# A change to a kernel

A Trainium2 kernel in Tile. Each change is traced through the code before it is run; then its result is given, and at the end why.

## The inputs

From the reference program:

~~~python
D_MODEL = 1024
BATCH = 1
SEQ = 1024
DEPTH = 1
GRID_W = 64
CTX_LEN = 256
HEAD_DIM = 64
NA_HEADS = 8
NA_WIDTH = NA_HEADS * HEAD_DIM
NA_WIN_H = 8
NA_WIN_W = 16
HY_WIDTH = D_MODEL // 2
HY_ORDER = 2
HY_SHORT = 3
HY_EMB = 33
HY_BANDS = (HY_EMB - 1) // 2
HY_FFN = 64
HY_FAST_DECAY = 0.3
HY_SLOW_DECAY = 1.5
HY_TARGET = 1e-2
HY_FILTER_SCALE = 0.008
HY_PROJ = (HY_ORDER + 1) * HY_WIDTH
FFN_HIDDEN = -(-(8 * D_MODEL) // (3 * 256)) * 256
N_MOD = 6
ROPE_THETA = 10000.0
RMS_EPS = 1e-6
NEG_INF = -1e30
IN_SPLITS = (NA_WIDTH, 2 * NA_WIDTH, 3 * NA_WIDTH, 3 * NA_WIDTH + HY_WIDTH,
             3 * NA_WIDTH + 2 * HY_WIDTH, 3 * NA_WIDTH + HY_PROJ, 3 * NA_WIDTH + HY_PROJ + D_MODEL)
IN_WIDTH = 3 * NA_WIDTH + HY_PROJ + 2 * D_MODEL
kernel_name = 'hybrid_na_hyena_dit_block'
_drawn_inputs = setup_inputs
def setup_inputs(seed: int = 0) -> dict:
    key = jax.random.key(seed)
    ks = jax.random.split(key, 32)
    f32 = jnp.float32
    def nrm(k, shape, scale):
        return jax.random.normal(k, shape, f32) * scale
    return {
        'x': nrm(ks[0], (BATCH, SEQ, D_MODEL), 1.0),
        'c': nrm(ks[1], (BATCH, D_MODEL), 1.0),
        'ctx': nrm(ks[2], (BATCH, CTX_LEN, D_MODEL), 1.0),
        'c_ctx': nrm(ks[3], (D_MODEL,), 1.0),
        'w_ada': nrm(ks[4], (DEPTH, D_MODEL, N_MOD * D_MODEL), D_MODEL ** -0.5),
        'b_ada': nrm(ks[5], (DEPTH, N_MOD * D_MODEL), 0.02),
        'norm1_g': 1.0 + nrm(ks[6], (DEPTH, D_MODEL), 0.02),
        'norm2_g': 1.0 + nrm(ks[7], (DEPTH, D_MODEL), 0.02),
        'w_in': nrm(ks[8], (DEPTH, D_MODEL, IN_WIDTH), D_MODEL ** -0.5),
        'na_rpb': nrm(ks[9], (DEPTH, NA_HEADS, 2 * NA_WIN_H - 1, 2 * NA_WIN_W - 1), 0.1),
        'hy_conv_w': nrm(ks[10], (DEPTH, HY_SHORT, HY_PROJ), HY_SHORT ** -0.5),
        'hy_conv_b': nrm(ks[11], (DEPTH, HY_PROJ), 0.02),
        'hy_ffn_w1': nrm(ks[12], (DEPTH, HY_EMB, HY_FFN), HY_EMB ** -0.5),
        'hy_ffn_b1': nrm(ks[13], (DEPTH, HY_FFN), 0.1),
        'hy_ffn_w2': nrm(ks[14], (DEPTH, HY_FFN, HY_FFN), HY_FFN ** -0.5),
        'hy_ffn_b2': nrm(ks[15], (DEPTH, HY_FFN), 0.1),
        'hy_sin_freq': 1.0 + nrm(ks[16], (DEPTH, HY_FFN), 0.05),
        'hy_ffn_w3': nrm(ks[17], (DEPTH, HY_FFN, 2 * HY_ORDER * HY_WIDTH), HY_FILTER_SCALE),
        'hy_bias': nrm(ks[18], (DEPTH, HY_ORDER, HY_WIDTH), 0.2),
        'w_na_o': nrm(ks[19], (DEPTH, NA_WIDTH, D_MODEL), NA_WIDTH ** -0.5),
        'w_hy_o': nrm(ks[20], (DEPTH, HY_WIDTH, D_MODEL), HY_WIDTH ** -0.5),
        'w_out': nrm(ks[21], (DEPTH, D_MODEL, D_MODEL), D_MODEL ** -0.5),
        'ffn_w1': nrm(ks[22], (DEPTH, D_MODEL, FFN_HIDDEN), D_MODEL ** -0.5),
        'ffn_w3': nrm(ks[23], (DEPTH, D_MODEL, FFN_HIDDEN), D_MODEL ** -0.5),
        'ffn_w2': nrm(ks[24], (DEPTH, FFN_HIDDEN, D_MODEL), FFN_HIDDEN ** -0.5),
        'final_g': 1.0 + nrm(ks[25], (D_MODEL,), 0.02),
    }
def setup_inputs(seed=0):
    import zlib
    import numpy as np
    out = dict(_drawn_inputs(seed))
    spreads = {}
    factors = {'norm1_g': 3.081, 'norm2_g': 6.051, 'na_rpb': 8.0, 'final_g': 2.835}
    for name, (base, spread) in spreads.items():
        noise = np.random.default_rng([zlib.crc32(name.encode()), seed]).standard_normal(out[name].shape)
        drawn = base * np.exp(spread * noise) if base else spread * noise
        out[name] = __import__('jax').numpy.asarray(drawn.astype(out[name].dtype))
    for name, factor in factors.items():
        out[name] = (out[name] * factor).astype(out[name].dtype)
    return out
~~~

## The kernel

This version passes the check below. Parts that the changes do not touch are left out, as marked.

~~~python
import math
from contextlib import ExitStack
import numpy as np
import concourse.bass as bass
import concourse.tile as tile
from concourse import mybir
from concourse.masks import make_identity
F32 = mybir.dt.float32
F32R = mybir.dt.float32r
AF = mybir.ActivationFunctionType
ALU = mybir.AluOpType
AX = mybir.AxisListType
PSUM = bass.MemoryType.PSUM
DRAM = bass.MemoryType.DRAM
P = 128
D = 1024
T = 1024
TC = 256
NH = 22
SIDE = 460
EPS = 1e-6
NEG = -1e30
CLASSES = ((0, 7), (4, 3), (2, 5), (6, 1))
S2 = math.sqrt(0.5)
RPB_FRONT = 144
RPB_LEN = 784
CBASE = (0, 8, 24, 32)
COFF = (15, 7, 7, -1)
TWO_PI = 2.0 * math.pi
C1 = 6.28125
C2 = TWO_PI - C1
MAGIC = 12582912.0
PI_LO = float(np.nextafter(np.float32(math.pi), np.float32(0)))
if PI_LO > math.pi:
    PI_LO = float(np.nextafter(np.float32(PI_LO), np.float32(0)))
def _constants():
# ... lines 37 to 42 left out
    for ci, ks in enumerate(CLASSES):
        for j, kk in enumerate(ks):
# ... lines 45 to 51 left out
    L = T
# ... lines 53 to 64 left out
    both = np.stack([dec, drev], 1).reshape(4, 2, P, 2, 2, 256)
# ... lines 66 to 78 left out
def _layout(i):
    A = lambda n: np.asarray(i[n])
    C = np.ascontiguousarray
# ... lines 82 to 93 left out
    for rb in range(2):
        for cb in range(4):
# ... lines 96 to 105 left out
    for j in range(2):
        r = slice(64 * j, 64 * j + 64)
        mlp[33 * j:33 * j + 33, r] = A("hy_ffn_w1")[0]
        mlp[r, P + 64 * j:P + 64 * j + 64] = A("hy_ffn_w2")[0]
        for n, k in enumerate(("hy_ffn_b1", "hy_ffn_b2", "hy_sin_freq")):
            mlp[r, 2 * P + n] = A(k)[0]
    out["mlp"] = mlp
# ... lines 113 to 119 left out
    out["w2"] = C(A("ffn_w2")[0].reshape(NH, P, D))
    out["fg"] = C(A("final_g")[None])
    return out
def _merged(*gens):
    live = [[g, n, 0] for g, n in gens]
    while live:
        live.sort(key=lambda e: (e[2] + 0.5) / e[1])
        e = live[0]
        try:
            n = next(e[0])
        except StopIteration:
            live.remove(e)
            continue
        n = 1 if n is None else n
        e[2] += n
        yield n
def _merge(*gens):
    for _ in _merged(*gens):
        pass
class Block:
    def __init__(self, tc, a, out, dump=None):
        self.tc, self.nc, self.a, self.out = tc, tc.nc, a, out
        self.ready = {}
    def split(self, hi, lo, src):
        self.nc.scalar.copy(hi, src)
        self.nc.vector.tensor_sub(lo, src, hi.bitcast(F32))
    def weights(self, pool, src, n=D, tag="w"):
        nc = self.nc
        raw = pool.tile([P, D], F32, tag=tag + "r", name=tag + "r")[:, :n]
        nc.sync.dma_start(raw, src)
        hi = pool.tile([P, D], F32R, tag=tag + "h", name=tag + "h")[:, :n]
        lo = pool.tile([P, D], F32R, tag=tag + "l", name=tag + "l")[:, :n]
        self.split(hi, lo, raw)
        return hi, lo
    def gemm(self, ps, w, x, nk, width=512, pos=0):
        nc = self.nc
        (wh, wl), (xh, xl) = w, x
        n = 3 * nk
        i = 0
        for k in range(nk):
            for ww, xx in ((wl, xh), (wh, xl), (wh, xh)):
                nc.tensor.matmul(ps, ww[:, k * P:(k + 1) * P], xx[:, k, pos:pos + width],
                                 start=(i == 0), stop=(i == n - 1))
                i += 1
    def setup(self, pool):
        nc, a = self.nc, self.a
        self.ident = pool.tile([P, P], F32, name="ident")
        make_identity(nc, self.ident)
        self.ones = pool.tile([P, P], F32, name="ones")
        nc.vector.memset(self.ones, 1.0)
        self.eps = pool.tile([P, 1], F32, name="eps")
        nc.vector.memset(self.eps, EPS)
        cc = pool.tile([P, 8, 2], F32, name="cc")
        nc.sync.dma_start(cc, a["cc"])
        self.cs = pool.tile([P, 48], F32, name="cs")
        nc.vector.memset(self.cs[:, 16:], 0.0)
        nc.scalar.activation(self.cs[:, 0:16], cc.rearrange("p k w -> p (k w)"), AF.Silu)
        self.ng = pool.tile([P, 2, 8], F32, name="ng")
        self.bcol = pool.tile([P, 2, 8], F32, name="bcol")
        self.cw = pool.tile([P, 12, 4], F32, name="cw")
        self.mod1 = pool.tile([P, 2, 2, 8], F32, name="mod1")
        self.mod2 = pool.tile([P, 2, 8], F32, name="mod2")
    def ada_early(self, pool, psf, ps):
        nc = self.nc
        b = pool.tile([P, 512], F32, tag="htmp", name="msb", bufs=3)
        nc.scalar.copy(b[:, 0:256], ps[:, 0:256])
        nc.vector.tensor_copy(b[:, 256:512], ps[:, 256:512])
        pt = psf.tile([P, 512], F32, tag="f", name="ada_t")
        for j in range(4):
            nc.tensor.transpose(pt[:, j * P:(j + 1) * P], b[:, j * P:(j + 1) * P], self.ident)
        v = pt.rearrange("p (k s j w) -> p s w j k", k=4, s=2, j=2)
        cols = lambda t: t.rearrange("p (j k) -> p j k", j=2)
        for w in range(2):
# ... lines 193 to 196 left out
    def rstd(self, pool, ssq, n, tag):
        nc = self.nc
        std = pool.tile([P, n], F32, tag=tag + "s", name=tag + "s")
        nc.scalar.activation(std, ssq, AF.Sqrt, bias=self.eps, scale=1.0 / D)
        r = pool.tile([P, n], F32, tag=tag, name=tag)
        nc.vector.reciprocal(r, std)
        return r
    def modulated(self, pool, psf, xs, n, mod, hi, lo):
        nc = self.nc
        for k in range(8):
            pt = psf.tile([P, 512], F32, tag="f", name="hT_ps")
            for j in range(n):
                nc.tensor.transpose(pt[:, j * P:(j + 1) * P], xs[j][:, k * P:(k + 1) * P], self.ident)
            h = pool.tile([P, 512], F32, tag="htmp", name="htmp", bufs=3)
# ... lines 211 to 217 left out
    def hidden(self, pool, wpool, mp, hid, w3, hT, hcT, psf):
        nc, a = self.nc, self.a
        xs = []
        ssq = pool.tile([P, 10], F32, name="ssq1")
        ps = psf.tile([P, 512], F32, tag="f", name="ada_ps")
        def load(j):
            x = pool.tile([P, D], F32, tag="x", name="x", bufs=8)
            nc.sync.dma_start(x, a["x"][j * P:(j + 1) * P, :] if j < 8 else a["ctx"][(j - 8) * P:(j - 7) * P, :])
            xs.append(x)
        def normed(j0, n, tag):
            for j in range(j0, j0 + n):
                junk = pool.tile([P, D], F32, tag="junk", name="junk", bufs=1)
                sq = nc.scalar.activation(junk, xs[j], AF.Square, accum_out=ssq[:, j:j + 1])
                if j0:
                    self.tc.keep_in_program_order(sq)
            r = self.rstd(pool, ssq[:, j0:j0 + n], n, tag)
            for j in range(n):
                nc.vector.tensor_scalar_mul(xs[j0 + j], xs[j0 + j], r[:, j:j + 1])
# ... lines 236 to 239 left out
        for k in range(8):
            w = pool.tile([P, 2048], F32, tag="wada", name="wada", bufs=3)
# ... lines 242 to 265 left out
    def filter_hidden(self, pool, hid, psf):
        nc, a = self.nc, self.a
        m = pool.tile([P, 2 * P + 3], F32, name="mlp")
        nc.scalar.dma_start(m, a["mlp"])
        z = pool.tile([P, T], F32, name="feat")
        nc.scalar.dma_start(z[0:66], a["feat"])
        w1, w2, col = m[0:66, 0:P], m[:, P:2 * P], m[:, 2 * P:]
        for w, src, b, dst in ((w1, z[0:66], 0, z), (w2, z, 1, hid)):
            arg = pool.tile([P, T], F32, tag="farg", name="farg", bufs=1)
            kf = pool.tile([P, T], F32, tag="fkf", name="fkf", bufs=1)
            for h in range(2):
                sl = slice(h * 512, (h + 1) * 512)
                ps = psf.tile([P, 512], F32, tag="f", name="mlp_ps")
# ... lines 279 to 287 left out
    def filters(self, pool, psf, hid, w3):
        nc, a = self.nc, self.a
        for hf in range(2):
            for o in range(2):
                v = [pool.tile([P, 4, 2, 256], F32, tag="v8", name="fv") for _ in range(2)]
                c0 = o * 512 + hf * 256
                for n2 in range(0, 8, 2):
                    for j in range(2):
                        dec = pool.tile([P, 512], F32, tag="dec", name="dec", bufs=2)
                        nc.sync.dma_start(dec, a["decay"][hf, n2 // 2, j])
                        ps = psf.tile([P, 512], F32, tag="f", name="filt_ps")
# ... lines 299 to 306 left out
                b = pool.tile([1, 256], F32, tag="hb", name="hb", bufs=1)
# ... lines 308 to 310 left out
                x = pool.tile([P, 4, 2, 256], F32, tag="v8", name="fx")
# ... lines 312 to 318 left out
                for ci in range(5):
                    if ci:
                        for j, us in enumerate(spectra()):
                            k = pool.tile([P, 512], F32, tag="ks", name="ks", bufs=3)
# ... lines 323 to 327 left out
    def forward(self, pool, psf, wp, wm):
        nc = self.nc
        bs = {}
        def level2(kappa, w):
            be = math.pi * (2 * kappa + 1) / 8
            t, g = math.tan(be), math.cos(be)
            x = pool.tile([P, 2, 2, 256], F32, tag="t4", name="x2")
            nc.vector.scalar_tensor_tensor(x[:, :, 0, :], w[:, 2:4, 1, :], t, w[:, 2:4, 0, :], op0=ALU.mult, op1=ALU.add)
            nc.vector.scalar_tensor_tensor(x[:, :, 1, :], w[:, 2:4, 0, :], -t, w[:, 2:4, 1, :], op0=ALU.mult, op1=ALU.add)
            fl = lambda u: u.rearrange("p a b c -> p (a b c)")
            for k, sg in ((kappa, g), (kappa + 4, -g)):
                b = pool.tile([P, 2, 2, 256], F32, tag="b", name="b", bufs=4)
                nc.vector.scalar_tensor_tensor(fl(b), fl(x), sg, fl(w[:, 0:2]), op0=ALU.mult, op1=ALU.add)
                bs[k] = b
        classes = list(range(4))
        queue = []
        def parts():
# ... lines 345 to 351 left out
            x = pool.tile([P, 2, 256], F32, tag="t2", name="x3", bufs=2)
            nc.vector.scalar_tensor_tensor(x[:, 0], b[:, 1, 1], t, b[:, 1, 0], op0=ALU.mult, op1=ALU.add)
            nc.vector.scalar_tensor_tensor(x[:, 1], b[:, 1, 0], -t, b[:, 1, 1], op0=ALU.mult, op1=ALU.add)
            m = pool.tile([P, 2, 3, P], F32, tag="mat", name="matf")
            nc.sync.dma_start(m, self.a["dft_f"][ci])
            for j in range(2):
                av = pool.tile([P, 2, 256], F32, tag="a", name="a")
                nc.vector.scalar_tensor_tensor(av, x, -g if j else g, b[:, 0], op0=ALU.mult, op1=ALU.add)
                queue.append((m[:, j], av))
        def spectra():
            for _ in range(2):
                yield self.dft(psf, *queue.pop(0))
        return parts, spectra
    def dft(self, psf, m, v):
        nc = self.nc
        ps = psf.tile([P, 512], F32, tag="f", name="dft_ps")
        nc.tensor.matmul(ps, m[:, 0], v.rearrange("p a b -> p (a b)"), start=True, stop=False)
        nc.tensor.matmul(ps[:, 0:256], m[:, 1], v[:, 1], start=False, stop=False)
        nc.tensor.matmul(ps[:, 256:512], m[:, 2], v[:, 0], start=False, stop=True)
        return ps
    def conv(self, pool, psf, psg, o, hf):
        nc = self.nc
        fl = lambda t: t.rearrange("p a b c -> p (a b c)")
        u = pool.tile([P, 8, 256], F32, tag="v8", name="u")
        nc.sync.dma_start(u, self.zd[o][hf])
        wp = pool.tile([P, 4, 2, 256], F32, tag="v8", name="wp")
        wm = pool.tile([P, 4, 2, 256], F32, tag="v8", name="wm")
# ... lines 379 to 384 left out
        def product(ci, us):
            m = pool.tile([P, 2, 3, P], F32, tag="mat", name="mati")
            nc.sync.dma_start(m, self.a["dft_i"][ci])
            ys = []
            for j in range(2):
                ks = pool.tile([P, 2, 256], F32, tag="k", name="k")
                nc.sync.dma_start(ks, self.spec[o][hf][ci][j])
                uv = us[j].rearrange("p (a b) -> p a b", a=2)
                t1 = pool.tile([P, 2, 256], F32, tag="t1", name="t1", bufs=1)
                t2 = pool.tile([P, 2, 256], F32, tag="t1b", name="t2", bufs=1)
                nc.vector.tensor_tensor(t1, uv, ks[:, 0:1, :].broadcast_to((P, 2, 256)), op=ALU.mult)
                nc.vector.tensor_tensor(t2, uv, ks[:, 1:2, :].broadcast_to((P, 2, 256)), op=ALU.mult)
                y = pool.tile([P, 2, 256], F32, tag="y", name="y")
# ... lines 398 to 401 left out
        def inverse(ys):
            pb = [self.dft(psf, *y) for y in ys]
            bp = pool.tile([P, 512], F32, tag="bp", name="bp")
            nc.scalar.copy(bp, pb[1])
            return pb[0], bp
        def combine(ci, pb, bp):
            k = CLASSES[ci][0]
            e = pool.tile([P, 2, 2, 256], F32, tag="b", name="e", bufs=4)
# ... lines 410 to 412 left out
            d = pool.tile([P, 2, 256], F32, tag="t2", name="d3", bufs=2)
# ... lines 414 to 417 left out
            if ci % 2:
                kap = k - 4
                (ea, ca), (eb, cb) = es.pop(kap), es.pop(k)
                w = pool.tile([P, 4, 2, 256], F32, tag="v8", name="wk")
                d = pool.tile([P, 2, 2, 256], F32, tag="t4", name="d2")
# ... lines 423 to 450 left out
        hx = pool.tile([P, 8, 256], F32, tag="v8", name="hx")
        nc.sync.dma_start(hx, self.hxd[o][hf])
        (w0, c0), (w2, c2) = wk[0], wk[2]
        y = pool.tile([P, 8, 256], F32, tag="v8", name="yo")
# ... lines 455 to 467 left out
        for c in range(2):
            st = self.stg.tile([P, T], F32, tag="o", name="yhT")
            for h in range(2):
                ps = psg.tile([P, 512], F32, tag="c", name="yh_ps", bufs=1)
# ... lines 472 to 476 left out
    def tokens(self, psg, src, n, dst):
        nc = self.nc
        for h in range((n + 3) // 4):
            m = min(4, n - 4 * h)
            ps = psg.tile([P, 512], F32, tag="c", name="tm_ps", bufs=1)
            for j in range(m):
                nc.tensor.transpose(ps[:, j * P:(j + 1) * P], src[:, (4 * h + j) * P:(4 * h + j + 1) * P], self.ident)
            st = self.stg.tile([P, 4, P], F32, tag="tm", name="tm")
            nc.scalar.copy(st[:, :m].rearrange("p a b -> p (a b)"), ps[:, :m * P])
            nc.gpsimd.dma_start(dst[:, 4 * h:4 * h + m], st[:, :m])
    def project(self, groups, wpool, psg, hT, hcT, between):
        nc = self.nc
        chunks = [f for g in groups for f in g]
        turn = []
        def half(f, w, st, ps, h):
            sl = slice(h * 512, (h + 1) * 512)
            pt = psg.tile([P, 512], F32, tag="g", name="in_ps")
# ... lines 494 to 500 left out
            elif f < 24:
                c0, c1, c2, cb = (self.cw[:, f - 12, n:n + 1] for n in range(4))
                nc.scalar.activation(st[:, sl], pt, AF.Identity, bias=cb, scale=c1)
                def tap(d0, d1, src, c):
                    nc.vector.scalar_tensor_tensor(st[:, d0:d1], src, c, st[:, d0:d1], op0=ALU.mult, op1=ALU.add)
                with self.tc.high_priority():
                    if h == 0:
                        edge = self.stg.tile([P, 1], F32, tag="edge", name="edge")
# ... lines 509 to 511 left out
                        tap(0, 511, ps[0][:, 1:512], c2)
                    else:
                        tap(512, 513, ps[1], c0)
                        tap(513, T, ps[2][:, 0:511], c0)
                        tap(511, T - 1, ps[2], c2)
            else:
                nc.scalar.activation(st[:, sl], pt, AF.Sigmoid)
        def finish(f, w, st):
            if 4 <= f < 12:
                pc = psg.tile([P, 512], F32, tag="c", name="ctx_ps", bufs=1)
                self.gemm(pc[:, 0:TC], w, hcT, 8, TC)
            for t in turn:
                self.tokens(psg, *t)
            turn.clear()
            if f < 8:
                nc.gpsimd.dma_start(self.qkd[f], st)
            elif f < 12:
                turn.append((st, 8, self.vd.rearrange("(n p) c -> p n c", p=P)[:, :, (f - 8) * P:(f - 7) * P]))
            elif f < 24:
                g, cc = (f - 12) // 4, f % 4
                turn.append((st, 8, (self.zd[0] if g == 0 else self.hxd[g - 1])[cc // 2][:, :, (cc % 2) * P:(cc % 2 + 1) * P]))
            else:
                nc.gpsimd.dma_start(self.gd[f - 24], st)
            if 4 <= f < 12:
                sc = self.stc.tile([P, TC], F32, tag="oc", name="projc")
                nc.scalar.copy(sc, pc[:, 0:TC])
                if f < 8:
                    nc.gpsimd.dma_start(self.kcd[f - 4], sc)
                else:
                    turn.append((sc, 2, self.vcd.rearrange("(n p) c -> p n c", p=P)[:, :, (f - 8) * P:(f - 7) * P]))
        for group in groups:
            ws = [self.ready.pop(f) for f in group]
            i = chunks.index(group[-1]) + 1
            if i < len(chunks) and chunks[i] not in self.ready:
                with self.tc.high_priority():
                    self.ready[chunks[i]] = self.weights(wpool, self.a["w_in"][chunks[i]])
            sts = [self.stg.tile([P, T], F32, tag="o", name="proj") for _ in group]
            pss = [[] for _ in group]
            for h in range(2):
                for f, w, st, ps in zip(group, ws, sts, pss):
                    half(f, w, st, ps, h)
                if group is groups[0]:
                    next(between)
            for f, w, st in zip(group, ws, sts):
                finish(f, w, st)
                yield
    def attention(self, pool, kpool, prep, pss, pst, psy):
        nc, a = self.nc, self.a
        rope = [kpool.tile([P, T], F32, name=f"rope{j}") for j in range(4)]
        for j in range(4):
            nc.sync.dma_start(rope[j], a["rope"][j])
        vg = self.vd.rearrange("(r c) f -> r c f", c=64)
        nbias = 4
        bias = [kpool.tile([P, 640], F32, name=f"bias{i}") for i in range(nbias)]
        for b in bias:
            nc.vector.memset(b[:, 0:256], 0.0)
        swap = [i ^ 16 for i in range(32)]
        tiles = {}
        def prepare(pr):
            fs = slice(pr * P, (pr + 1) * P)
            v = pool.tile([P, 16, P], F32, tag="v", name="v", bufs=2)
            for cb in range(4):
                for r in range(4):
                    nc.gpsimd.dma_start(v[32 * r:32 * r + 32].rearrange("p (a b) f -> p a b f", b=4)[:, :, cb, :],
                                        vg[:, CBASE[cb]:CBASE[cb] + 32, fs].rearrange("(a b) c f -> b c a f", b=4)[r])
            vc = pool.tile([P, 2, P], F32, tag="vc", name="vc", bufs=2)
            nc.gpsimd.dma_start(vc, self.vcd.rearrange("(n p) c -> p n c", p=P)[:, :, fs])
            tl = {"v": v, "vc": vc, "q": [], "qr": []}
            tl["kr"] = [prep.tile([P, T], F32R, tag=n, name=n, bufs=2) for n in ("krh", "krl")]
            x = prep.tile([P, 512], F32, tag="raw", name="kcraw", bufs=3)
            nc.sync.dma_start(x[:, 0:TC], self.kcd[pr])
            tl["kc"] = [prep.tile([P, TC], F32R, tag=n, name=n, bufs=2) for n in ("kch", "kcl")]
            self.split(*tl["kc"], x[:, 0:TC])
            for h in range(2):
                sl = slice(512 * h, 512 * h + 512)
                for nm, src in (("k", self.qkd[4 + pr]), ("q", self.qkd[pr])):
                    x = prep.tile([P, 512], F32, tag="raw", name=nm + "raw", bufs=3)
                    nc.sync.dma_start(x, src[:, sl])
                    s = prep.tile([P, 512], F32, tag="shuf", name="shuf", bufs=2)
                    nc.vector.stream_shuffle(s, x, swap)
                    if nm == "q":
                        q = [prep.tile([P, 512], F32R, tag=n, name=n, bufs=3) for n in ("qh", "ql")]
                        self.split(*q, x)
                        tl["q"].append(q)
                    cos, sin = rope[:2] if nm == "q" else rope[2:]
                    nc.vector.tensor_tensor(x, x, cos[:, sl], op=ALU.mult)
                    nc.vector.tensor_tensor(s, s, sin[:, sl], op=ALU.mult)
                    nc.vector.tensor_add(x, x, s)
                    if nm == "q":
                        q = [prep.tile([P, 512], F32R, tag=n, name=n, bufs=3) for n in ("qrh", "qrl")]
                        self.split(*q, x)
                        tl["qr"].append(q)
                    else:
                        self.split(tl["kr"][0][:, sl], tl["kr"][1][:, sl], x)
            tiles[pr] = tl
        grid = lambda t, b: t[b:b + 64].rearrange("p (r c) -> p r c", c=64)
        def scores(it, pr, rb, cb):
            tl = tiles[pr]
            qb = slice(cb * P, (cb + 1) * P)
            halves = []
            for hh in range(2):
                b = 64 * hh
                bt = bias[(2 * it + hh) % nbias]
                nc.sync.dma_start(bt[:, 256:640], a["rpb"][2 * pr + hh, rb, cb])
                qs = [t[b:b + 64, qb] for t in tl["qr"][rb]]
                qc = [t[b:b + 64, qb] for t in tl["q"][rb]]
                kw = [grid(t, b)[:, 4 * rb:4 * rb + 12, CBASE[cb]:CBASE[cb] + 32] for t in tl["kr"]]
                kc = [t[b:b + 64] for t in tl["kc"]]
                ps = pss.tile([P, T], F32, tag="s", name="s_ps")
                halves.append((ps, bt, qs, qc, kw, kc))
            order = ((1, 0), (0, 1), (0, 0))
            for i, (qq, kk) in enumerate(order):
                for ps, _, qs, _, kw, _ in halves:
                    nc.tensor.matmul(ps[:, 512:896], qs[qq], kw[kk], start=(i == 0), stop=(i == 2))
            for i, (qq, kk) in enumerate(order):
                for ps, _, _, qc, _, kc in halves:
                    nc.tensor.matmul(ps[:, 256:512], qc[qq], kc[kk], start=(i == 0), stop=(i == 2))
            pes = []
            for ps, bt, *_ in halves:
                s = pool.tile([P, 640], F32, tag="s", name="s", bufs=3)
                mx = pool.tile([P, 4], F32, tag="mx", name="mx", bufs=8)
                nc.vector.tensor_tensor_reduce(s, ps[:, 256:896], bt, -1.0, 3e38, ALU.add, ALU.min, mx[:, 0:1])
                pe = pool.tile([P, 640], F32, tag="pe", name="pe", bufs=4)
                nc.scalar.activation(pe, s, AF.Exp, bias=mx[:, 0:1], scale=-1.0, accum_out=mx[:, 1:2])
                pes.append((pe, mx))
            for pe, mx in pes:
                nc.vector.reciprocal(mx[:, 2:3], mx[:, 1:2])
                nc.vector.tensor_scalar_mul(pe, pe, mx[:, 2:3])
            return [pe for pe, _ in pes]
        def turn(pe):
            pt = pst.tile([P, T], F32, tag="t", name="pt_ps")
            for c in range(5):
                nc.tensor.transpose(pt[:, c * P:(c + 1) * P], pe[:, c * P:(c + 1) * P], self.ident)
            pts = pool.tile([P, 640], F32, tag="pts", name="pts", bufs=4)
            nc.scalar.copy(pts, pt[:, 0:640])
            return pts
        yrow = {}
        def values(pts, pr, rb, cb):
            tl = tiles[pr]
            yp = psy.tile([P, 512], F32, tag="f", name="y_ps")
            for c in range(5):
                vv = tl["vc"][:, c, :] if c < 2 else tl["v"][:, 4 * (rb + c - 2) + cb, :]
                for hh in range(2):
                    ch = slice(64 * hh, 64 * hh + 64)
                    nc.tensor.matmul(yp[ch, 0:P], vv[:, ch], pts[hh][:, c * P:(c + 1) * P], start=(c == 0), stop=(c == 4),
                                     tile_position=(0, 64 * hh))
            if rb == 0 and cb == 0:
                yrow[0] = pool.tile([P, T], F32, tag="yrow", name="yrow", bufs=2)
            dst = yrow[0].rearrange("p (r c) -> p r c", c=64)[:, 8 * rb:8 * rb + 8, 16 * cb:16 * cb + 16]
            nc.scalar.copy(dst, yp[:, 0:P].rearrange("p (r c) -> p r c", c=16))
            if rb == 1 and cb == 3:
                nc.gpsimd.dma_start(self.yad[pr], yrow[0])
        items = [(pr, rb, cb) for pr in range(4) for rb in range(2) for cb in range(4)]
        prepare(0)
        yield
        one, two = {}, {}
        for it in range(len(items) + 2):
            if it < len(items):
                if it % 8 == 2 and it // 8 < 3:
                    prepare(it // 8 + 1)
                one[it] = scores(it, *items[it])
            p0, p1 = one.pop(it - 1, (None, None))
            if p0 is not None:
                two[it - 1] = [turn(p0)]
            if it >= 2:
                values(two.pop(it - 2), *items[it - 2])
            if p1 is not None:
                two[it - 1].append(turn(p1))
            yield
    def hyena_out(self, pool, wo, ps1):
        nc, a = self.nc, self.a
        yh = [pool.tile([P, 4, T], F32R, name=n, bufs=1) for n in ("yhh", "yhl")]
        for c in range(4):
            for h in range(2):
                sl = slice(h * 512, (h + 1) * 512)
                raw = pool.tile([P, 512], F32, tag="g", name="yhraw")
                nc.sync.dma_start(raw, self.yhd[c][:, sl])
                self.split(yh[0][:, c, sl], yh[1][:, c, sl], raw)
        yield
        for f in range(8):
            w = self.weights(wo, a["why"][f], 512, "wf")
            for h in range(2):
                sl = slice(h * 512, (h + 1) * 512)
                ps = ps1.tile([P, 512], F32, tag="f", name="hy_ps")
                self.gemm(ps, w, yh, 4, 512, h * 512)
                g = pool.tile([P, 512], F32, tag="g", name="ghy")
                nc.sync.dma_start(g, self.gd[8 + f][:, sl])
                nc.vector.tensor_tensor(g, ps, g, op=ALU.mult)
                nc.gpsimd.dma_start(self.hyd[f][:, sl], g)
                yield
    def ada_sums(self, pool):
        nc, a = self.nc, self.a
        for part in range(2, 6):
            acc = pool.tile([P, D], F32, tag="aacc", name="aacc", bufs=1)
            nc.vector.memset(acc, 0.0)
            nc.sync.dma_start(acc[0:1, :], a["b_ada"][0:1, part * D:(part + 1) * D])
            for k in range(8):
                w = pool.tile([P, D], F32, tag="wal", name="wal", bufs=1)
                nc.sync.dma_start(w, a["w_ada"][k, :, part * D:(part + 1) * D])
                nc.vector.scalar_tensor_tensor(acc, w, self.cs[:, 2 * k:2 * k + 1], acc, op0=ALU.mult, op1=ALU.add)
                yield 1.2
            nc.gpsimd.dma_start(self.accd[part], acc)
    def ada_late(self, pool, psf, part, gate):
        nc = self.nc
        for h in range(2):
            sl = slice(h * 512, (h + 1) * 512)
            acc = pool.tile([P, 512], F32, tag="acc", name="acc")
            nc.sync.dma_start(acc, self.accd[part][:, sl])
            ps = psf.tile([P, 512], F32, tag="f", name="al_ps")
            if gate is not None:
                nc.tensor.matmul(ps, self.ones, acc, start=True, stop=True)
                nc.scalar.copy(gate[:, sl], ps)
                continue
            for k in range(4):
                nc.tensor.matmul(ps[:, 2 * k:2 * k + 2], acc[:, k * P:(k + 1) * P], self.ones[:, 0:2],
                                 start=True, stop=True)
            src = ps[:, 0:8].rearrange("p (k t) -> p k t", t=2)[:, :, 0]
            ks = slice(4 * h, 4 * h + 4)
            if part == 3:
                nc.vector.tensor_copy(self.mod2[:, 1, ks], src)
            else:
                nc.vector.scalar_tensor_tensor(self.mod2[:, 0, ks], src, 1.0, self.ng[:, 1, ks],
                                               op0=ALU.add, op1=ALU.mult)
        yield
    def run(self):
        tc, nc, a = self.tc, self.nc, self.a
        with ExitStack() as top:
            E = top.enter_context
            cpool = E(tc.tile_pool(name="const", bufs=1))
            dr = E(tc.tile_pool(name="scratch", bufs=1, space=DRAM))
            dt = lambda n, s: dr.tile(list(s), F32, name=n)
# ... lines 743 to 756 left out
            with ExitStack() as s1:
                E1 = s1.enter_context
                hpool = E1(tc.tile_pool(name="hT", bufs=1))
                hT = [hpool.tile([P, 8, T], F32R, name=n) for n in ("hTh", "hTl")]
                wpool = E1(tc.tile_pool(name="w", bufs=2))
                psg = E1(tc.tile_pool(name="psg", bufs=3, space=PSUM))
                psf = E1(tc.tile_pool(name="psf", bufs=4, space=PSUM))
                first = ExitStack()
                fpool0 = first.enter_context(tc.tile_pool(name="filt0", bufs=1, side="right"))
                hid = fpool0.tile([P, T], F32, name="hid")
                w3 = fpool0.tile([P, D], F32, name="fw3")
                hcT = [fpool0.tile([P, 8, TC], F32R, name=n) for n in ("hcTh", "hcTl")]
                self.stg = E1(tc.tile_pool(name="stg", bufs=2))
                order = [[4, 5]] + [[f] for f in list(range(6, 24)) + list(range(4)) + list(range(24, 40))]
                self.stc = first.enter_context(tc.tile_pool(name="stc", bufs=2, side="right"))
                with tc.tile_pool(name="mlp", bufs=1, side="right") as mp:
                    with tc.tile_pool(name="x0", bufs=1, side="right") as xp:
                        hidden = self.hidden(xp, wpool, mp, hid, w3, hT, hcT, psf)
                        next(hidden)
                        proj = self.project(order, wpool, psg, hT, hcT, hidden)
                        next(proj)
                def side():
                    with tc.tile_pool(name="filt", bufs=3, side="right") as fp:
                        fgen = self.filters(_Bufs(fp, t4=1, mat=2, a=2, b=4), psf, hid, w3)
                        yield from _merged((fgen, 97), (self.ada_sums(fp), 39))
                    first.close()
                    with tc.tile_pool(name="conv", bufs=4, side="right") as cp:
                        cp = _Bufs(cp, t4=2, bp=2)
                        for o in range(2):
                            for hf in range(2):
                                yield from self.conv(cp, psf, psg, o, hf)
                _merge((side(), SIDE), (proj, 39))
            with ExitStack() as s3:
                E3 = s3.enter_context
                gp = E3(tc.tile_pool(name="gates", bufs=1))
                g1 = gp.tile([P, D], F32, name="g1")
                g2 = gp.tile([P, D], F32, name="g2")
                wf = E3(tc.tile_pool(name="wf", bufs=2))
                with ExitStack() as s4:
                    E4 = s4.enter_context
                    pss = E4(tc.tile_pool(name="pss", bufs=2, space=PSUM))
                    pst = E4(tc.tile_pool(name="pst", bufs=1, space=PSUM))
                    psy = E4(tc.tile_pool(name="psy", bufs=1, space=PSUM))
                    ps1 = E4(tc.tile_pool(name="ps1", bufs=1, space=PSUM))
                    kp = E4(tc.tile_pool(name="attk", bufs=1, side="right"))
                    pp = E4(tc.tile_pool(name="prep", bufs=2, side="right"))
                    ap = E4(tc.tile_pool(name="att", bufs=2))
                    hp = E4(tc.tile_pool(name="hyo", bufs=2))
                    lp = E4(tc.tile_pool(name="adal2", bufs=1))
                    def late():
                        for part, g in ((2, g1), (3, None), (4, None), (5, g2)):
                            yield from self.ada_late(lp, ps1, part, g)
                    _merge((self.attention(ap, kp, pp, pss, pst, psy), 35), (self.hyena_out(hp, wf, ps1), 17), (late(), 4))
                psf = E3(tc.tile_pool(name="psf3", bufs=8, space=PSUM))
                xpool = E3(tc.tile_pool(name="x1", bufs=1))
                x1 = [xpool.tile([P, D], F32, name=f"x1_{j}") for j in range(8)]
                with tc.tile_pool(name="w4b", bufs=3, side="right") as mp:
                    with tc.tile_pool(name="w4", bufs=2, side="right") as wp:
                        last = self.mix(wp, wf, mp, psf, g1, x1)
                    hp = E3(tc.tile_pool(name="h2", bufs=1))
                    h2 = [[hp.tile([P, 8, 512], F32R, name=f"h2{h}{n}") for n in "hl"] for h in range(2)]
                    with tc.tile_pool(name="n5", bufs=2) as np_:
                        for half in range(2):
# ... lines 820 to 822 left out
                            if half == 0:
                                self.ready["w1"] = self.weights(wf, a["w1"][0], D, "wf")
                                self.ready["w3"] = self.weights(wf, a["w3"][0], D, "wf")
                self.ffn(s3, wf, psf, g2, x1, h2)
    def mix(self, wp, wo, mp, psf, g1, x1):
        nc, a = self.nc, self.a
        ya = [wp.tile([P, 4, T], F32R, name=n, bufs=1) for n in ("yah", "yal")]
        for c in range(4):
            raw = wp.tile([P, T], F32, tag="yaraw", name="yaraw", bufs=4)
            nc.sync.dma_start(raw, self.yad[c])
            self.split(ya[0][:, c, :], ya[1][:, c, :], raw)
        G = 2
        gs = []
        for f in range(8):
            wn = self.weights(wo, a["wna"][f], 512, "wf")
            raw = wp.tile([P, D], F32, tag="wor4", name="wor", bufs=2)
            nc.sync.dma_start(raw, a["wout"][f])
            nc.vector.tensor_tensor(raw, raw, g1, op=ALU.mult)
            w = [mp.tile([P, D], F32R, tag=t, name=t) for t in ("wouh", "woul")]
            self.split(w[0], w[1], raw)
            m = [mp.tile([P, T], F32R, tag=t, name=t) for t in ("mh", "ml")]
            for h in range(2):
                sl = slice(h * 512, (h + 1) * 512)
                ps = psf.tile([P, 512], F32, tag="f", name="na_ps")
                self.gemm(ps, wn, ya, 4, 512, h * 512)
                ga = wp.tile([P, 2, 512], F32, tag="gate", name="gate")
                nc.sync.dma_start(ga[:, 0], self.gd[f][:, sl])
                nc.sync.dma_start(ga[:, 1], self.hyd[f][:, sl])
                nc.vector.tensor_tensor(ga[:, 0], ps, ga[:, 0], op=ALU.mult)
                nc.vector.tensor_add(ga[:, 0], ga[:, 0], ga[:, 1])
# ... lines 853 to 863 left out
    def rows(self, psf, x1, gs, j, name):
# ... lines 865 to 867 left out
        for h in range(2):
            sl = slice(h * 512, (h + 1) * 512)
            ps = psf.tile([P, 512], F32, tag="f", name=name)
# ... lines 871 to 876 left out
    def second_norm(self, np_, psf, x1, half, h2):
        nc = self.nc
        ssq = np_.tile([P, 4], F32, tag="ssq", name="ssq2")
        xn = []
        for jj in range(4):
            t = np_.tile([P, D], F32, tag="xn", name="xn", bufs=4)
            nc.scalar.activation(t, x1[4 * half + jj], AF.Square, accum_out=ssq[:, jj:jj + 1])
            xn.append(t)
        r = self.rstd(np_, ssq, 4, "rstd2")
        for jj in range(4):
            nc.vector.tensor_scalar_mul(xn[jj], x1[4 * half + jj], r[:, jj:jj + 1])
        self.modulated(np_, psf, xn, 4, self.mod2, h2[0], h2[1])
    def ffn(self, s3, wf, psf, g2, x1, h2):
        tc, nc, a = self.tc, self.nc, self.a
        wp = s3.enter_context(tc.tile_pool(name="w6", bufs=2))
        fg = wp.tile([P, D], F32, name="fg", bufs=1)
        nc.sync.dma_start(fg, a["fg"].broadcast_to((P, D)))
        G = 2
        gs = []
        for c in range(NH):
            wa = self.ready.pop("w1", None) or self.weights(wf, a["w1"][c], D, "wf")
            wb = self.ready.pop("w3", None) or self.weights(wf, a["w3"][c], D, "wf")
            raw = wp.tile([P, D], F32, tag="w2r", name="w2r", bufs=1)
            nc.sync.dma_start(raw, a["w2"][c])
            nc.vector.tensor_tensor(raw, raw, g2, op=ALU.mult)
            w2 = [wp.tile([P, D], F32R, tag=t, name=t, bufs=G) for t in ("w2h", "w2l")]
            self.split(w2[0], w2[1], raw)
            g = [wp.tile([P, T], F32R, tag=t, name=t, bufs=G + 1) for t in ("gh", "gl")]
            for h in range(2):
                sl = slice(h * 512, (h + 1) * 512)
                pa = psf.tile([P, 512], F32, tag="f", name="a_ps")
                self.gemm(pa, wa, h2[h], 8)
                pb = psf.tile([P, 512], F32, tag="f", name="b_ps")
                self.gemm(pb, wb, h2[h], 8)
                t = wp.tile([P, 512], F32, tag="silu", name="silu")
# ... lines 912 to 917 left out
            for j in range(8):
                self.rows(psf, x1[j], gs, j, "w2_ps")
                if c == NH - 1:
                    ssq = wp.tile([P, 1], F32, tag="ssq3", name="ssq3")
                    junk = wp.tile([P, D], F32, tag="w2r", name="junk3", bufs=1)
# ... lines 923 to 927 left out
class _Bufs:
    def __init__(self, pool, **bufs):
        self.pool, self.bufs = pool, bufs
    def tile(self, shape, dtype, tag, name, bufs=None):
        return self.pool.tile(shape, dtype, tag=tag, name=name, bufs=bufs or self.bufs.get(tag))
def program(nc, shapes):
    args = {n: nc.dram_tensor(f"in_{n}", s, F32, kind="ExternalInput").ap() for n, s in shapes.items()}
    out = nc.dram_tensor("out_y", (T, D), F32, kind="ExternalOutput").ap()
    with tile.TileContext(nc) as tc:
        Block(tc, args, out).run()
def kernel(**inputs):
    import concourse.bacc as bacc
    from concourse.bass_utils import run_bass_kernel_spmd
    arrays = {**_layout(inputs), **_constants()}
    nc = bacc.Bacc("TRN2", target_bir_lowering=False, num_devices=1)
    program(nc, {n: v.shape for n, v in arrays.items()})
    r = run_bass_kernel_spmd(nc, [{f"in_{n}": v for n, v in arrays.items()}], core_ids=[0])
    return np.asarray(r.results[0]["out_y"]).reshape(1, T, D)
~~~

## The check

Each version is built for the chip and then run in the instruction-level simulator with its race detector on. The run must end, and the outputs must be finite and agree with the reference within bounds. A version can fail by a data race, a semaphore race, a deadlock, NaN or inf, wrong values, a read of memory that it has not written, or a refusal by the build. The simulator fills memory that was never written with NaN and refuses most reads of bytes that still belong to an earlier tile. Tile gives a tile its slot at its first write; tiles of one tag take their slots in the order in which the code first writes them, while other ready work may be reordered; a deadlock over slots is found when the kernel is built.

## Change 1, to the kernel above

~~~diff
--- before.py
+++ after.py
@@ -563,8 +563,8 @@
         vg = self.vd.rearrange("(r c) f -> r c f", c=64)
         nbias = 4
         bias = [kpool.tile([P, 640], F32, name=f"bias{i}") for i in range(nbias)]
-        for b in bias:
-            nc.vector.memset(b[:, 0:256], 0.0)
+        for i, b in enumerate(bias):
+            nc.vector.memset(b[:, 0:256] if i % 2 else b[:, 384:640], 0.0)
         swap = [i ^ 16 for i in range(32)]
         tiles = {}
         def prepare(pr):
@@ -572,20 +572,20 @@
             v = pool.tile([P, 16, P], F32, tag="v", name="v", bufs=2)
             for cb in range(4):
                 for r in range(4):
-                    nc.gpsimd.dma_start(v[32 * r:32 * r + 32].rearrange("p (a b) f -> p a b f", b=4)[:, :, cb, :],
+                    nc.sync.dma_start(v[32 * r:32 * r + 32].rearrange("p (a b) f -> p a b f", b=4)[:, :, cb, :],
                                         vg[:, CBASE[cb]:CBASE[cb] + 32, fs].rearrange("(a b) c f -> b c a f", b=4)[r])
             vc = pool.tile([P, 2, P], F32, tag="vc", name="vc", bufs=2)
-            nc.gpsimd.dma_start(vc, self.vcd.rearrange("(n p) c -> p n c", p=P)[:, :, fs])
+            nc.sync.dma_start(vc, self.vcd.rearrange("(n p) c -> p n c", p=P)[:, :, fs])
             tl = {"v": v, "vc": vc, "q": [], "qr": []}
             tl["kr"] = [prep.tile([P, T], F32R, tag=n, name=n, bufs=2) for n in ("krh", "krl")]
-            x = prep.tile([P, 512], F32, tag="raw", name="kcraw", bufs=3)
+            x = prep.tile([P, 512], F32, tag="raw", name="kcraw", bufs=2)
             nc.sync.dma_start(x[:, 0:TC], self.kcd[pr])
             tl["kc"] = [prep.tile([P, TC], F32R, tag=n, name=n, bufs=2) for n in ("kch", "kcl")]
             self.split(*tl["kc"], x[:, 0:TC])
             for h in range(2):
                 sl = slice(512 * h, 512 * h + 512)
                 for nm, src in (("k", self.qkd[4 + pr]), ("q", self.qkd[pr])):
-                    x = prep.tile([P, 512], F32, tag="raw", name=nm + "raw", bufs=3)
+                    x = prep.tile([P, 512], F32, tag="raw", name=nm + "raw", bufs=2)
                     nc.sync.dma_start(x, src[:, sl])
                     s = prep.tile([P, 512], F32, tag="shuf", name="shuf", bufs=2)
                     nc.vector.stream_shuffle(s, x, swap)
@@ -594,9 +594,9 @@
                         self.split(*q, x)
                         tl["q"].append(q)
                     cos, sin = rope[:2] if nm == "q" else rope[2:]
-                    nc.vector.tensor_tensor(x, x, cos[:, sl], op=ALU.mult)
-                    nc.vector.tensor_tensor(s, s, sin[:, sl], op=ALU.mult)
-                    nc.vector.tensor_add(x, x, s)
+                    nc.gpsimd.tensor_tensor(x, x, cos[:, sl], op=ALU.mult)
+                    nc.gpsimd.tensor_tensor(s, s, sin[:, sl], op=ALU.mult)
+                    nc.gpsimd.tensor_tensor(x, x, s, op=ALU.add)
                     if nm == "q":
                         q = [prep.tile([P, 512], F32R, tag=n, name=n, bufs=3) for n in ("qrh", "qrl")]
                         self.split(*q, x)
@@ -608,50 +608,58 @@
         def scores(it, pr, rb, cb):
             tl = tiles[pr]
             qb = slice(cb * P, (cb + 1) * P)
-            halves = []
+            ps = pss.tile([P, 1536], F32, tag="s", name="s_ps")
+            heads = []
             for hh in range(2):
                 b = 64 * hh
                 bt = bias[(2 * it + hh) % nbias]
-                nc.sync.dma_start(bt[:, 256:640], a["rpb"][2 * pr + hh, rb, cb])
+                nc.sync.dma_start(bt[:, 256:640] if hh else bt[:, 0:384], a["rpb"][2 * pr + hh, rb, cb])
                 qs = [t[b:b + 64, qb] for t in tl["qr"][rb]]
                 qc = [t[b:b + 64, qb] for t in tl["q"][rb]]
                 kw = [grid(t, b)[:, 4 * rb:4 * rb + 12, CBASE[cb]:CBASE[cb] + 32] for t in tl["kr"]]
                 kc = [t[b:b + 64] for t in tl["kc"]]
-                ps = pss.tile([P, T], F32, tag="s", name="s_ps")
-                halves.append((ps, bt, qs, qc, kw, kc))
-            order = ((1, 0), (0, 1), (0, 0))
-            for i, (qq, kk) in enumerate(order):
-                for ps, _, qs, _, kw, _ in halves:
-                    nc.tensor.matmul(ps[:, 512:896], qs[qq], kw[kk], start=(i == 0), stop=(i == 2))
-            for i, (qq, kk) in enumerate(order):
-                for ps, _, _, qc, _, kc in halves:
-                    nc.tensor.matmul(ps[:, 256:512], qc[qq], kc[kk], start=(i == 0), stop=(i == 2))
+                heads.append((bt, (qs, kw), (qc, kc)))
+            turns = ((1, 0), (0, 1), (0, 0))
+            near = (ps[:, 128:512], ps[:, 1024:1408])
+            ctx = (ps[:, 512:768], ps[:, 768:1024])
+            for hh, part, i in ((0, 1, 0), (1, 2, 0), (1, 2, 1), (0, 1, 1), (1, 2, 2), (0, 1, 2),
+                                (1, 1, 0), (1, 1, 1), (0, 2, 0), (0, 2, 1), (1, 1, 2), (0, 2, 2)):
+                q, k = heads[hh][part]
+                qq, kk = turns[i]
+                nc.tensor.matmul((near if part == 1 else ctx)[hh], q[qq], k[kk], start=(i == 0), stop=(i == 2))
             pes = []
-            for ps, bt, *_ in halves:
-                s = pool.tile([P, 640], F32, tag="s", name="s", bufs=3)
-                mx = pool.tile([P, 4], F32, tag="mx", name="mx", bufs=8)
-                nc.vector.tensor_tensor_reduce(s, ps[:, 256:896], bt, -1.0, 3e38, ALU.add, ALU.min, mx[:, 0:1])
-                pe = pool.tile([P, 640], F32, tag="pe", name="pe", bufs=4)
+            for hh in range(2):
+                s = pool.tile([P, 640], F32, tag="s", name="s", bufs=2)
+                mx = pool.tile([P, 4], F32, tag="mx", name="mx", bufs=10)
+                nc.vector.tensor_tensor_reduce(s, ps[:, 128 + 640 * hh:768 + 640 * hh], heads[hh][0], -1.0, 3e38,
+                                               ALU.add, ALU.min, mx[:, 0:1])
+                pe = pool.tile([P, 640], F32, tag="pe", name="pe", bufs=6)
                 nc.scalar.activation(pe, s, AF.Exp, bias=mx[:, 0:1], scale=-1.0, accum_out=mx[:, 1:2])
                 pes.append((pe, mx))
             for pe, mx in pes:
                 nc.vector.reciprocal(mx[:, 2:3], mx[:, 1:2])
                 nc.vector.tensor_scalar_mul(pe, pe, mx[:, 2:3])
             return [pe for pe, _ in pes]
-        def turn(pe):
-            pt = pst.tile([P, T], F32, tag="t", name="pt_ps")
-            for c in range(5):
-                nc.tensor.transpose(pt[:, c * P:(c + 1) * P], pe[:, c * P:(c + 1) * P], self.ident)
-            pts = pool.tile([P, 640], F32, tag="pts", name="pts", bufs=4)
-            nc.scalar.copy(pts, pt[:, 0:640])
-            return pts
+        def turn(pes):
+            pt = pst.tile([P, 1536], F32, tag="t", name="pt_ps")
+            out = []
+            for hh, pe in enumerate(pes):
+                for c in range(5):
+                    o = 640 * hh + c * P
+                    nc.tensor.transpose(pt[:, o:o + P], pe[:, c * P:(c + 1) * P], self.ident)
+            for hh in range(2):
+                pts = pool.tile([P, 640], F32, tag="pts", name="pts", bufs=4)
+                nc.scalar.copy(pts, pt[:, 640 * hh:640 * hh + 640])
+                out.append(pts)
+            return out
         yrow = {}
         def values(pts, pr, rb, cb):
             tl = tiles[pr]
             yp = psy.tile([P, 512], F32, tag="f", name="y_ps")
             for c in range(5):
-                vv = tl["vc"][:, c, :] if c < 2 else tl["v"][:, 4 * (rb + c - 2) + cb, :]
                 for hh in range(2):
+                    n, m = (c - 2, c) if hh else (c, c - 3)
+                    vv = tl["vc"][:, m, :] if m in (0, 1) else tl["v"][:, 4 * (rb + n) + cb, :]
                     ch = slice(64 * hh, 64 * hh + 64)
                     nc.tensor.matmul(yp[ch, 0:P], vv[:, ch], pts[hh][:, c * P:(c + 1) * P], start=(c == 0), stop=(c == 4),
                                      tile_position=(0, 64 * hh))
@@ -665,18 +673,15 @@
         prepare(0)
         yield
         one, two = {}, {}
-        for it in range(len(items) + 2):
+        for it in range(len(items) + 3):
             if it < len(items):
                 if it % 8 == 2 and it // 8 < 3:
                     prepare(it // 8 + 1)
                 one[it] = scores(it, *items[it])
-            p0, p1 = one.pop(it - 1, (None, None))
-            if p0 is not None:
-                two[it - 1] = [turn(p0)]
-            if it >= 2:
-                values(two.pop(it - 2), *items[it - 2])
-            if p1 is not None:
-                two[it - 1].append(turn(p1))
+            if it - 2 in one:
+                two[it - 2] = turn(one.pop(it - 2))
+            if it - 3 in two:
+                values(two.pop(it - 3), *items[it - 3])
             yield
     def hyena_out(self, pool, wo, ps1):
         nc, a = self.nc, self.a
@@ -794,7 +799,7 @@
                 wf = E3(tc.tile_pool(name="wf", bufs=2))
                 with ExitStack() as s4:
                     E4 = s4.enter_context
-                    pss = E4(tc.tile_pool(name="pss", bufs=2, space=PSUM))
+                    pss = E4(tc.tile_pool(name="pss", bufs=1, space=PSUM))
                     pst = E4(tc.tile_pool(name="pst", bufs=1, space=PSUM))
                     psy = E4(tc.tile_pool(name="psy", bufs=1, space=PSUM))
                     ps1 = E4(tc.tile_pool(name="ps1", bufs=1, space=PSUM))
~~~

### Trace

1. The hunks, in order.
- Bias memset: odd `bias` tiles zero columns 0:256, even ones 384:640.
- `prepare`: `v` and `vc` loads move from GpSimd to Sync; tag `raw` goes from 3 slots to 2.
- Rope multiplies and add move to GpSimd.
- `scores`: one PSUM tile `[P, 1536]` for both heads, new bias target, a new 12-matmul order, new reduce windows; `s` bufs 2, `mx` 10, `pe` 6.
- `turn`: both heads in one `[P, 1536]` PSUM tile.
- `values`: V chunk chosen per head.
- Loop: skew 2 for `turn`, 3 for `values`.
- `pss` bufs 2 to 1.

2. PSUM space. `pss` 1536 × 4 = 6144 B = 3 banks, one slot; `pst` 3 banks; `psy` 1; `ps1` 1. Total 8 of 8 banks. `psf3` opens after `s4` closes. It fits exactly.

3. SBUF growth per partition: `pe` +2 × 2560, `s` −2560, `raw` −2048, `mx` two small slots. Net about +0.6 KiB. The total cannot be formed, since `run` is partly left out; growth is small.

4. Bias coverage. Is every column of `bt` written? The index is `(2 * it + hh) % 4`, whose parity equals `hh`. For it=0: tiles 0, 1; it=1: tiles 2, 3; it=31: tiles 2, 3. Even tiles: DMA 0:384, memset 384:640. Odd tiles: memset 0:256, DMA 256:640. All 640 columns are written, and the layouts are [near | ctx] for head 0 and [ctx | near] for head 1.

5. Reduce windows. Head 0 reads `ps[:, 128:768]` = `near[0]` (128:512) then `ctx[0]` (512:768). Head 1 reads 768:1408 = `ctx[1]` (768:1024) then `near[1]` (1024:1408). Both match step 4. Columns 0:128 and 1408:1536 are never read. One PSUM input, one SBUF input: legal for VectorE.

6. Banks of the matmul outputs, 512 fp32 each: `near[0]` bank 0; `ctx[0]` and `ctx[1]` both bank 1; `near[1]` bank 2. None crosses a bank boundary. `heads[hh][1]` is `(qs, kw)`, `heads[hh][2]` is `(qc, kc)`. The query operand has 128 columns, so every output covers all four quadrants. Head 0 operands start at partition 0, head 1 at partition 64, 64 rows each. The Trainium skill, "TensorE: Matmul & The Clock Gate", states that the row tile follows the operands' start partition, so the heads are different row tiles.

7. The twelve matmuls by hand:
- 1 (0,1,0): bank 0, rows 0, start
- 2 (1,2,0): bank 1, rows 64, start
- 3 (1,2,1): bank 1, rows 64
- 4 (0,1,1): bank 0, rows 0
- 5 (1,2,2): bank 1, rows 64, stop
- 6 (0,1,2): bank 0, rows 0, stop
- 7 (1,1,0): bank 2, rows 64, start
- 8 (1,1,1): bank 2, rows 64
- 9 (0,2,0): bank 1, rows 0, start
- 10 (0,2,1): bank 1, rows 0
- 11 (1,1,2): bank 2, rows 64, stop
- 12 (0,2,2): bank 1, rows 0, stop

Each group gets i = 0, 1, 2 once, in order.

8. Does a `start` break an open group? The Trainium skill, "PSUM — Partial Sum Buffer", states that a first matmul clears the written-bits of its whole bank on its quadrants and leaves the data. In bank 1 the head 1 group is finished at matmul 5; matmul 9 clears the bits afterwards, nothing accumulates onto 768:1024 again, and its data stays readable. Matmuls 7 and 1 are alone in their banks. On the next item matmul 2 starts bank 1 afresh. The sums are right.

9. Is bank 1 written from two row tiles without order? Matmuls 2, 3, 5 write it from rows 64; matmuls 9, 10, 12 from rows 0, in the same tile and the same quadrants. The same PSUM page states that different row tiles may not access one bank at the same time and that software must synchronise them; measured, the result is a collision error. Before the change each head had its own `s_ps` tile. Tile gives two TensorE instructions queue order only, which does not cover row tiles, and the diff adds no dependency from 5 to 9.

10. Do matmuls 6, 7, 8 separate them? Matmuls start and complete in program order, and different row tiles overlap with a few ns between starts. Order by start and end does not say that 5 has completed before 9 starts. Matmul 9 follows 6 on rows 0, and 7, 8 follow 5 on rows 64, so on the chip the array is probably past 5 when 9 streams: two 384-column matmuls on rows 64 lie between. That is timing; no semaphore or line states it. All inputs (`q`, `qr`, `kr`, `kc`) can be ready early, so no wait need fall between 5 and 9. Whether the intervening same-row-tile matmuls count as order, the Trainium skill does not say. The suspicion stays open, on every item from it=0.

11. `turn`. Transposes go to `o` = 0…512 and 640…1152, multiples of 128, none crossing 512 or 1024. All use 128 partitions, one row tile, and nothing accumulates. Copies read 0:640 and 640:1280, all written. Bank 1 is shared, but both copies follow the transposes within one tile.

12. `values`. hh=0: c=0,1,2 gives m=−3,−2,−1, so `v` with n=0,1,2; c=3,4 gives m=0,1, so `vc`. hh=1: c=0,1 gives `vc`; c=2,3,4 gives n=0,1,2. Both match step 5. Largest index 4 × (1+2) + 3 = 15 < 16. The outputs sit on partitions 0:64 and 64:128, separate quadrants.

13. Slots. `pe`: at `scores(it)`, items it−2, it−1, it are live, 6 tiles for 6 slots. `pts`: `turn(it−2)` comes before `values(it−3)`, 4 tiles for 4 slots. `s`: freed by its Exp. `raw`: each tile is consumed before the next but one is loaded. `v`, `vc` (2 slots): `prepare(2)` at it=10 needs pair 0's slot, whose last reader `values(7)` is written later in that same trip. `values(7)` needs only `turn(7)` from it=9 and the `psy` slot, not the Sync loads nor `scores(10)`. Tile may reorder ready work, so no cycle forms. Trips end at it=34 with `values(31)`, which stores `yad[3]`.

14. Engines. The `v` and `vc` loads are fp32 to fp32 without cast, legal on Sync; 128 runs of 512 B each. The GpSimd operations touch only SBUF fp32, each core on its own partitions, and Tile adds the semaphores to `stream_shuffle` and `split`. With `pss` at one slot, the next `scores` waits for both reduces.

15. Weighing. Space, coverage, written-bits, indices and slots close. One fault remains: bank 1 written by two row tiles within one tile, matmul 5 against matmul 9, with only queue order between. It would be met in the first `scores` call. The spacing of three matmuls leaves room for a pass, but no line orders the pair, so the race detector is expected to report a PSUM bank conflict.

Verdict before the run: it fails with a data race (chance of passing: 40 in 100).

### Result

The version failed with a data race.

~~~text
PsumBankConflict: PSUM bank conflict (core 0): PE WRITE(s_ps_5587) and the earlier PE WRITE(s_ps_5587) both use PSUM bank 1, partitions 0-31, and nothing orders them: the earlier instruction is PE instruction #2757 and engine PE is only synchronized with PE instructions through #2752. PSUM collision: two Tensor Engine matmuls from different row tiles (stationary operands at SBUF partitions 64 and 0, tiling mode 64x128) write the same PSUM bank quadrant (partitions 0-127 and 0-127) without ordering. The PE array runs different row tiles of one tiling mode concurrently; on trn2 this is NRT error 1004 (PSUM_COLLISION) at 4 or more fp32 columns per matmul and silently wrong sums at 1-2 columns.
Prior Instruction I-5594 :  PE Matmult out=[dt.float32@s_ps_5587_set+768:[[1536, 128], [1, 256]]] in=[dt.float32r@kch_5501_set+16384:[[256, 64], [1, 256]], dt.float32r@qh_5518_set+32768:[[512, 64], [1, 128]]] start_tensor_calc=False stop_tensor_calc=True tile_size=(64, 128) tile_position=(64, 0) 
Current Instruction I-5598 :  PE Matmult out=[dt.float32@s_ps_5587_set+512:[[1536, 128], [1, 256]]] in=[dt.float32r@kch_5501_set:[[256, 64], [1, 256]], dt.float32r@ql_5519_set:[[512, 64], [1, 128]]] start_tensor_calc=True stop_tensor_calc=False tile_size=(64, 128) tile_position=(0, 0) 
~~~

## Trying a fix

Step 9 found this fault: prior I-5594 is matmul 5 (rows 64, `s_ps` +768), current I-5598 is matmul 9 (rows 0, +512), both bank 1, synchronized only through #2752. Each head needs its own banks; merging `psy` into `ps1` frees the fourth without splitting the shared tile.

~~~diff
--- before.py
+++ after.py
@@ -609,5 +609,5 @@
             tl = tiles[pr]
             qb = slice(cb * P, (cb + 1) * P)
-            ps = pss.tile([P, 1536], F32, tag="s", name="s_ps")
+            ps = pss.tile([P, 2048], F32, tag="s", name="s_ps")
             heads = []
             for hh in range(2):
@@ -621,6 +621,6 @@
                 heads.append((bt, (qs, kw), (qc, kc)))
             turns = ((1, 0), (0, 1), (0, 0))
-            near = (ps[:, 128:512], ps[:, 1024:1408])
-            ctx = (ps[:, 512:768], ps[:, 768:1024])
+            near = (ps[:, 128:512], ps[:, 1536:1920])
+            ctx = (ps[:, 512:768], ps[:, 1280:1536])
             for hh, part, i in ((0, 1, 0), (1, 2, 0), (1, 2, 1), (0, 1, 1), (1, 2, 2), (0, 1, 2),
                                 (1, 1, 0), (1, 1, 1), (0, 2, 0), (0, 2, 1), (1, 1, 2), (0, 2, 2)):
@@ -632,5 +632,5 @@
                 s = pool.tile([P, 640], F32, tag="s", name="s", bufs=2)
                 mx = pool.tile([P, 4], F32, tag="mx", name="mx", bufs=10)
-                nc.vector.tensor_tensor_reduce(s, ps[:, 128 + 640 * hh:768 + 640 * hh], heads[hh][0], -1.0, 3e38,
+                nc.vector.tensor_tensor_reduce(s, ps[:, 128 + 1152 * hh:768 + 1152 * hh], heads[hh][0], -1.0, 3e38,
                                                ALU.add, ALU.min, mx[:, 0:1])
                 pe = pool.tile([P, 640], F32, tag="pe", name="pe", bufs=6)
@@ -802,5 +802,4 @@
                     pss = E4(tc.tile_pool(name="pss", bufs=1, space=PSUM))
                     pst = E4(tc.tile_pool(name="pst", bufs=1, space=PSUM))
-                    psy = E4(tc.tile_pool(name="psy", bufs=1, space=PSUM))
                     ps1 = E4(tc.tile_pool(name="ps1", bufs=1, space=PSUM))
                     kp = E4(tc.tile_pool(name="attk", bufs=1, side="right"))
@@ -812,5 +811,5 @@
                         for part, g in ((2, g1), (3, None), (4, None), (5, g2)):
                             yield from self.ada_late(lp, ps1, part, g)
-                    _merge((self.attention(ap, kp, pp, pss, pst, psy), 35), (self.hyena_out(hp, wf, ps1), 17), (late(), 4))
+                    _merge((self.attention(ap, kp, pp, pss, pst, ps1), 35), (self.hyena_out(hp, wf, ps1), 17), (late(), 4))
                 psf = E3(tc.tile_pool(name="psf3", bufs=8, space=PSUM))
                 xpool = E3(tc.tile_pool(name="x1", bufs=1))
~~~

Head 0 now keeps banks 0 and 1, head 1 banks 2 and 3, and the reduce windows 128:768 and 1280:1920 follow. PSUM is 4 + 3 + 1 = 8 banks. The new risk is the single slot of tag `f`, shared by `y_ps`, `hy_ps` and `al_ps`; each is filled and drained within one generator step, so no cycle over slots is expected. A second fault hidden behind the first remains possible but less likely than a pass. Chance of passing: 87 in 100.

The patched version passed the check.

The run confirms that the patch cures the fault: each bank of `s_ps` now sees one row tile, and the outputs agree with the reference. It was not run on a chip. "Each head needs its own banks" is too strict, since a real wait would also order the pair. Given up is the slot that `y_ps` had to itself: it now takes turns with `hy_ps` and `al_ps`, so `values` cannot overlap their use of it. No other printed place shows the slip.

## Why change 1 failed

The rule that decides is in the Trainium skill, "PSUM — Partial Sum Buffer": matmuls of different row tiles must not access one bank at once, and software must order them. Queue order is not that order.

Before the change each head took its own two-bank tile, `ps = pss.tile([P, T], ...)`, inside the `hh` loop, so no tile was written from both row tiles.

On a chip an overlap raises status 1004 at 256 columns; whether these two writes overlap across three intervening matmuls is not run.

The trace in hindsight. The forecast was right, and step 9 decided it. The result settles the doubt of step 10: the checker does not count matmuls 6, 7 and 8 as order. One number is false. Step 14 says "128 runs of 512 B each"; that fits each `v` load (32 × 4 runs), but the `vc` load has 128 × 2 = 256 runs.

The patched version keeps the bias layout, the slot counts of `s`, `mx`, `pe` and `raw`, the moves to Sync and GpSimd, `turn`, `values` and the loop skew, so its pass bears out steps 4, 11 and 12. Step 3 could form no SBUF total, and the pass shows that the space suffices. Step 8 stays untested for bank 1, because the patched version no longer lets head 0 clear the bits of a bank that holds head 1's finished sums.

To carry over. When a change packs several matmul outputs into one PSUM tile, list for each output its bank (column // 512) and the start partition of its operands. Two outputs in one bank and quadrant from different row tiles of one tiling mode need separate banks, or a real wait or an explicit drain between them; matmuls placed between them state no order, and the race detector does not count them as one.
